# A change to a kernel

A Trainium2 kernel in Tile. Each change is traced through the code before it is run; then its result is given, and at the end why.

## The inputs

From the reference program:

~~~python
D_MODEL = 1024
BATCH = 1
SEQ = 1024
DEPTH = 1
DEC_BATCH = 8
DEC_SEQ = 1
PAST_LEN = 2048
PAGE_SIZE = 128
D_MIX = D_MODEL
D_RWKV = D_MIX // 2
D_ATTN = D_MIX - D_RWKV
HEAD_DIM = 64
H_RWKV = D_RWKV // HEAD_DIM
N_Q_HEADS = D_ATTN // HEAD_DIM
N_KV_HEADS = max(1, N_Q_HEADS // 4)
GQA_GROUP = N_Q_HEADS // N_KV_HEADS
D_KV = N_KV_HEADS * HEAD_DIM
D_DECAY_LORA = 32
D_AAA_LORA = 32
D_GATE_LORA = 96
D_SHIFT = 3 * D_RWKV + D_DECAY_LORA + D_AAA_LORA + D_GATE_LORA
D_IN_PROJ = D_SHIFT + D_ATTN + 2 * D_KV
WINDOW = 128
ATTN_BLOCK = 128
ROPE_DIM = HEAD_DIM // 4
ROPE_THETA = 500000.0
ATTN_SCALE = HEAD_DIM ** -0.5
D_FF = 4 * D_MODEL
RMS_EPS = 1e-6
LNX_EPS = 64e-5
NEG_INF = -1e30
kernel_name = 'hymba_rwkv7_swa_sink_decode_step'
_first_inputs = setup_inputs
~~~

The reference program's inputs, by name, type and shape:

~~~text
x_prompt: float32 [1, 1024, 1024]
x_sample: float32 [8, 1, 1024]
state_wkv: float32 [1, 8, 8, 64, 64]
state_shift: float32 [1, 8, 1, 1696]
cache_k_win: float32 [1, 8, 128, 2, 64]
cache_v_win: float32 [1, 8, 128, 2, 64]
norm_mix_w: float32 [1, 1024]
w_in: float32 [1, 1024, 2464]
mu_shift: float32 [1, 1696]
w0: float32 [1, 512]
w_decay_up: float32 [1, 32, 512]
a0: float32 [1, 512]
w_a_up: float32 [1, 32, 512]
w_g_up: float32 [1, 96, 512]
k_k: float32 [1, 512]
k_a: float32 [1, 512]
r_k: float32 [1, 8, 64]
ln_x_w: float32 [1, 512]
ln_x_b: float32 [1, 512]
q_norm_w: float32 [1, 64]
k_norm_w: float32 [1, 64]
sinks: float32 [1, 8]
w_out: float32 [1, 1024, 1024]
norm_ffn_w: float32 [1, 1024]
w_ffn_up: float32 [1, 1024, 4096]
w_ffn_down: float32 [1, 4096, 1024]
~~~

## The kernel

This version passes the check below. Parts that the changes do not touch are left out, as marked.

~~~python
import math
from contextlib import ExitStack
import numpy as np
import concourse.bacc as bacc
import concourse.bass as bass
import concourse.tile as tile
from concourse import mybir
from concourse.bass_utils import run_bass_kernel_spmd
F32 = mybir.dt.float32
F32R = mybir.dt.float32r
ALU = mybir.AluOpType
AF = mybir.ActivationFunctionType
AX = mybir.AxisListType
MUL, ADD, SUB, MAX, POW = ALU.mult, ALU.add, ALU.subtract, ALU.max, ALU.pow
NT = 1032
NP = 1024
NS = 8
# ... lines 18 to 23 stand in the diff
NEG = -1e30
CST = {}
def _consts():
    parts, off = [], 0
    def add(name, a):
        nonlocal off
        a = np.asarray(a, np.float32)
        b = np.zeros((128, a.shape[1]), np.float32)
        b[: a.shape[0]] = a
        CST[name] = (off, a.shape[1])
# ... lines 34 to 43 left out
        tt = np.arange(65)[None] - 1
# ... lines 45 to 52 left out
    x0 = np.broadcast_to(np.eye(16).reshape(1, 256), (64, 256))
# ... lines 54 to 85 left out
    d["w_out"] = tiles(g["w_out"][0])
    d["w_up"] = tiles(g["w_ffn_up"][0])
# ... lines 88 to 118 left out
    def half(v):
        return np.broadcast_to(v.reshape(v.shape[0], 8, 2, 32), (8, 8, 2, 32)).reshape(128, 32)
# ... lines 121 to 141 left out
    "o_vws": (8, 128, 128),
}
PAD = 0.03
HOT = 1
HOT0 = 0.3
# ... lines 147 to 157 stand in the diff
R = dict(s_back=2.73, s_X=5.89, s_solve=7.24, s_front=0, s_rest=7.46, s_evac=0.9, s_hprep=2.39, s_post=1.1, s_cons=0, s_w=0, s_wl=8.97, s_attn=5.31, s_dense=8.9, s_phase=7.89, mix_load=2.45, sample=5.62, decode=3.98, blocks=5.16, norm=3.48)
WIN = []
ENG = lambda nc: (nc.tensor, nc.vector, nc.scalar, nc.gpsimd, nc.sync)
def build(tc, A, stop=None):
    nc = tc.nc
    V, S, G, T, SP = nc.vector, nc.scalar, nc.gpsimd, nc.tensor, nc.sync
    PSUM = bass.MemoryType.PSUM
    es = ExitStack()
    def pool(name, side=None, space=None):
        kw = dict(reuse_waits="tile") if space is None else dict(space=space)
        if side:
            kw["side"] = side
# ... lines 170 to 198 stand in the diff
    def op(e, cost, outs, ins, fn, rows=None):
        return e, cost, names(outs), names(ins), fn, rows
    ticks, dmas, shape = {}, [0.0], [None]
    def finish(e, t, cost, rows):
        if e is SP:
            dmas[0] = max(t + 1.1, dmas[0]) + cost - 1.1
            return dmas[0]
        if e is T:
            first, last, active = rows
            if shape[0] != first:
# ... lines 209 to 216 left out
        e, cost, outs, ins = o[:4]
# ... lines 218 to 254 left out
    def size(a):
        n = 1
        for d in a.shape[1:]:
            n *= d
        return n
    def act(out, in_, func=AF.Copy, **kw):
        c = 0.05 if in_.name[0] == "p" else 0.1
        return op(S, c + size(out) / 1200 + 0.12 * ("accum_out" in kw) + 0.15 * hasattr(kw.get("scale"), "name") + 0.09 * hasattr(kw.get("bias"), "name"), [out] + ([kw["accum_out"]] if "accum_out" in kw else []),
                  [in_, kw.get("scale"), kw.get("bias")],
                  lambda: S.activation(out=out, in_=in_, func=func, **kw))
    def tt(e, out, a, b, o, more=0.0):
        c = 0.07 + size(out) / 960 if e is V else 0.1 + size(out) / 450 if o != POW else 0.25 + size(out) / 6
        return op(e, c + more, [out], [a, b], lambda: e.tensor_tensor(out=out, in0=a, in1=b, op=o), ports(out, a, b))
    def ts(e, out, a, s1, op0, s2=None, op1=None):
# ... lines 269 to 272 left out
    def stt(out, a, s, b, op0, op1):
        return op(V, (0.13 if hasattr(s, "name") else 0.07) + size(out) / 960, [out], [a, s, b],
                  lambda: V.scalar_tensor_tensor(out=out, in0=a, scalar=s, in1=b, op0=op0, op1=op1), ports(out, a, b))
# ... lines 276 to 288 left out
        t, free, now, first, active, outs, ins, fns = 0.0, {}, None, None, 0.0, [], [], []
# ... lines 290 to 317 left out
    def mm(out, lhsT, rhs, start=True, stop=True):
        return burst((out, lhsT, rhs, start, stop))
    def tr(out, in_, idn):
        return burst((out, in_, idn))
    def dma(out, in_):
        return op(SP, 1.1 + 4e-6 * out.shape[0] * size(out) / 0.36, [out], [in_], lambda: SP.dma_start(out, in_))
    def bc(ap, shape):
        return ap.to_broadcast(shape)
    streams, done = [], {}
    def spawn(rank, gen):
        streams.append([rank, gen, None, None])
# ... lines 329 to 343 left out
    HOLD = dict(d="s_evac", ffn="s_evac", e="s_attn", o="s_attn", a="s_front", y="s_rest")
# ... lines 345 to 392 left out
    own, held, free_at = {}, {}, [{} for _ in range(7)]
    def get(kind, shape, name):
        yield lambda on=HOLD.get(kind): held.get(kind, 0) < LIM[kind] and len(own) < 7
        i = min((i for i in range(7) if i not in own.values()), key=lambda i: max(free_at[i].values(), default=0.0))
        t = tl(pp_, shape, f"b{i}", 1, name)
        own[t.name] = i
        psums.add(t.name)
        kinds[t.name] = kind
        held[kind] = held.get(kind, 0) + 1
        return t
    def get2(kind, shape, name):
        yield lambda on=HOLD.get(kind): held.get(kind, 0) <= LIM[kind] - 2 and len(own) < 6
# ... lines 405 to 408 left out
    def put(t):
        i = own.pop(t.name)
        held[kinds[t.name]] -= 1
        free_at[i] = slot_use(t.name)
# ... lines 413 to 418 left out
    wp = es.enter_context(pool("w", "left"))
    rwc = es.enter_context(pool("rwc", "right"))
    hs_, rws, ats, rss, rfs = [ExitStack() for _ in range(5)]
    hp = hs_.enter_context(pool("h", "left"))
    xsp = es.enter_context(pool("xs", "right"))
    rp = rws.enter_context(pool("rw", "right"))
    ap_ = ats.enter_context(pool("attn", "right"))
    rsp = rss.enter_context(pool("rws", "right"))
    rf = rfs.enter_context(pool("rwf", "right"))
    x0 = [tl(rf, [128, 2, 256], t, b, "x0") for t, b in (("t", 2), ("t", 2), ("E2", 1), ("ff", 1))]
    XK = [x0[k // 2][:, k % 2, :] for k in range(8)] * 2
    def load_x():
        i = len(XK)
        if i < 64:
            c0, n = QS[i // 16]
# ... lines 434 to 441 stand in the diff
            else:
                late.append(dma(t, A[src]))
        return t
    for k in range(4):
        do(dma(x0[k], A["xT"][:, 2 * k:2 * k + 2, 0:256]))
    cst = persist(const, [128, sum(n for _, n in CST.values())], "cst", "cst", True)
    C = {k: cst[:, o:o + n] for k, (o, n) in CST.items()}
    ident = C["ident"]
    pf = persist(const, [128, PF["n"]], "pf", "pf", True)
    def par(n, i=0):
        return pf[:, PF[n] + i:PF[n] + i + 1]
# ... lines 453 to 456 left out
    W = []
    halves, raws, his = [], [], []
    def ffn_units():
        ups = [(g, f) for g in range(8) for f in range(4)]
        units = ups[:5]
        for g in range(8):
            units += [(g, None)] + ups[4 * g + 5:4 * g + 9]
        return units
    def w_list():
        for c in range(4):
            halves.extend((A[n][i], M) if M == 32 else (A[n][0, i], M) for i in range(2) for n, M in (("w_wl", 32), ("w_in", 128)))
            halves.extend((A["w_in"][m, i], 128) for m in list(range(1, 13)) + [17, 18, 13, 14, 15, 16] for i in range(2))
        w_out = [(A["w_out"][m, i], 128) for m in range(8) for i in range(2)]
        def ffn_w(units):
            for g, f in units:
                if f is None:
                    yield from [(A["w_down"][g, m], 128) for m in range(8)]
# ... lines 474 to 500 stand in the diff
        return W[j]
    evac = []
    def s_evac():
        i = 0
        while not done.get("last") or i < len(evac):
            yield lambda: len(evac) > i or done.get("last")
            if len(evac) > i:
                gen, ps = evac[i]
                for r in gen:
                    if r == "free":
# ... lines 511 to 525 left out
    def dense(M, n, x, consumer, last=None):
        ps = yield from get("d", [M, n], "ps_d")
        for i in range(2):
            hi, lo = yield from weights()
            for j in range(4):
                k = 4 * i + j
                yield lambda on="s_hprep" if x is HH.get(0) or not MX else "mix_load" if x in MX.values() else "norm": len(x) > k
                xh, xl = x[k]
                yield mm(ps, hi[:, j, :], xh, start=(k == 0), stop=False)
                yield mm(ps, hi[:, j, :], xl, start=False, stop=False)
                yield mm(ps, lo[:, j, :], xh, start=False, stop=(k == 7))
                if last is not None:
                    done["hk"] = 8 * last + k + 1
            done["w"] += 1
        evac.append((consumer(n, ps), ps))
    def split(hi, lo, src, e=None):
        yield act(hi, src)
        yield tt(e or V, lo, src, hi.bitcast(F32), SUB)
    def rms_rs(pl, ssq, n, name):
        nb = (n + 127) // 128
        pr = yield from get("f", [128, nb], "ps_" + name)
# ... lines 547 to 553 stand in the diff
        return rs
    def rms_bc(rs, n, name):
        pb = yield from get("f", [128, n], "pb_" + name)
        for b in range((n + 127) // 128):
            w = min(128, n - 128 * b)
            yield mm(pb[:, 128 * b:128 * b + w], bc(rs[:, b:b + 1], [128, 128]), ident[:, 128 - w:])
        return pb
    HH = {}
    def rs_first():
        evens = [tl(hp, [128, 256], t, 2, "sq0") for t in ("hf", "hf", "P", "P")]
# ... lines 564 to 575 left out
        rs = tl(hp, [128, 4], "rs", 2, "rs_m0")[:, :2]
# ... lines 577 to 584 left out
        ps = yield from get("y", [128, 256], "warm")
# ... lines 586 to 590 left out
        ssq = tl(hp, [128, n], "ssq")
# ... lines 592 to 601 left out
    def hprep(c):
        c0, n = QS[c]
        rs = yield from (ssq_rs(c) if c else rs_first())
        pb = yield from rms_bc(rs, n, f"m{c}")
# ... lines 606 to 612 left out
        def scaled(k):
            hf = tl(hp, [128, n], "hf", 2, "hf")
            yield stt(hf, XK[16 * c + 8 + k], par("norm_mix_w", k), pbs, MUL, MUL)
            if c or k < XR:
                yield from load_x()
            return hf
        nxt = yield from scaled(0)
        for k in range(8):
# ... lines 621 to 625 left out
            if k < 7:
                nxt = yield from scaled(k + 1)
# ... lines 628 to 630 left out
        if c == 0:
            put(pb)
# ... lines 633 to 636 left out
    dv = tl(rwc, [128, 14 + 4 * 6], name="dv")
    kk4 = pf[:, PF["k_k"]:PF["k_k"] + 4]
    ka4 = pf[:, PF["k_a"]:PF["k_a"] + 4]
    fp = tl(rwc, [128, 4, 4], name="fp")
# ... lines 641 to 649 stand in the diff
    ps9 = persist(rwc, [128, 20, 9], "ps9")
    mixs = persist(rwc, [128, 8, 8], "mixs")
    pcol = persist(rwc, [128, 14, 2], "pcol")
    qb = persist(rwc, [128, 8, 8], "qb")
    krs = persist(rwc, [128, 8], "krs")
# ... lines 655 to 685 left out
    TW, AL, GL, XQ = {}, {}, {}, {}
    def shifted(c, rows, mui, dst_fn, i9):
        def consumer(n, ps):
            i = len(post)
            yield lambda on="s_post": done.get("post", 0) > i - 2
            P = tl(hp, [128, 1 + n], "P", 2)[:rows]
            yield act(P[:, 1:], ps)
            post.append(rest(n, P))
# ... lines 694 to 706 left out
    def lora(c):
# ... lines 708 to 733 left out
        ps = []
        for M in (32, 128):
            ps.append((yield from get("d", [M, n], "ps_d")))
        for i in range(2):
            j0 = done.setdefault("w", 0)
            for j in range(4):
                k = 4 * i + j
                yield lambda on="s_hprep": len(HH[c]) > k
                xh, xl = HH[c][k]
                for t in range(2):
                    yield lambda on="s_wl": len(W) > j0 + t
                    hi, lo = W[j0 + t]
                    yield mm(ps[t], hi[:, j, :], xh, start=(k == 0), stop=False)
                    yield mm(ps[t], hi[:, j, :], xl, start=False, stop=False)
                    yield mm(ps[t], lo[:, j, :], xh, start=False, stop=(k == 7))
            done["w"] += 2
        for t in range(2):
            evac.append((cons_[t](n, ps[t]), ps[t]))
    def pairs(c):
        n = QS[c][1]
# ... lines 754 to 760 stand in the diff
                        yield stt(xq[:, i, :], P[:, 0:256], mu, a[:, 0:256], MUL, ADD)
                        done["x", d] = i
                    yield from dense(128, n, HH[c], shifted(c, 128, 2 + 4 * j + p, dst, 4 * j + p))
    def ctile(name, bufs=2):
        return tl(ap_, [128, 264], name, bufs)
    def head_rs(sq, n, name):
        nb = n // 128
        pr = yield from get("f", [128, 3, 2], "ps_" + name)
        for b in range(nb):
            yield mm(pr[:, b, :], sq[:, 128 * b:128 * b + 128], C["sel2"])
        if n % 128:
            yield mm(pr[:8, nb, :], sq[:, 128 * nb:128 * nb + 8], C["sel2"])
        rs = tl(ap_, [128, 3, 2], "hrs", 2)
# ... lines 774 to 788 left out
    KR, KS, VT, QT = {}, {}, {}, {}
    cons = []
# ... lines 791 to 802 left out
        yield lambda on="s_cons": done.get("cons", 0) > k - QB
    def kcons(c):
        def consumer(n, ps):
            yield from slot(6 * c)
            sq, kw = ctile("qsq", QB), ctile("qw", QB)
            yield act(sq[:, :n], ps, AF.Square)
            yield act(kw[:, :n], ps)
            cons.append(rest(n, sq, kw))
# ... lines 811 to 836 left out
        def consumer(n, ps):
            yield from slot(6 * c + 1)
            vw = ctile("qw", QB)
            yield act(vw[:, :n], ps)
            cons.append(rest(n, vw))
# ... lines 842 to 852 left out
        def consumer(n, ps):
            yield from slot(6 * c + 2 + qt)
            sq, qw = ctile("qsq", QB), ctile("qw", QB)
            yield act(sq[:, :n], ps, AF.Square)
            yield act(qw[:, :n], ps, AF.Copy, scale=par("q_w"))
            cons.append(rest(n, sq, qw))
# ... lines 859 to 885 left out
        st = tl(ap_, [128, 6, 2, 2], f"st{qt % 2}", 2)
# ... lines 887 to 957 left out
        pl, (sh, b) = (rsp if tag in ("Ms", "Xs", "xt") else rf, FT[tag]) if tag in FT else (rp, BT[tag])
# ... lines 959 to 988 left out
        tw, al, xq = TW[q], AL[q], XQ[d]
        xr, xk, xv = [xq[:, j:j + 4:3, :] for j in range(3)]
        U = [(u, p0 + u, slice(128 * (p0 + u), 128 * (p0 + u) + 128)) for u in range(2)]
# ... lines 992 to 995 left out
        yield act(sg, pz, AF.Tanh, scale=0.5)
# ... lines 997 to 1018 left out
        yield lambda on="s_post": done.get(("x", d), -1) >= 5
# ... lines 1020 to 1055 left out
        yield lambda on="s_back": d < 2 or done.get(("back", d - 2))
# ... lines 1057 to 1073 left out
        yield lambda on="s_rest": d < 2 or done.get(("tail", d - 2))
# ... lines 1075 to 1115 left out
        yield act(Y, pY, AF.Copy, scale=C["low16"])
# ... lines 1117 to 1156 left out
        py = PY[d] = yield from get("y", [128, 2, 2, 2, 64], "py")
        def yo(c, u, h):
            return py[hr[(c + h) % 2], u, c // 2, h, :]
        uh = [(u, h) for u in range(2) for h in range(2)]
# ... lines 1161 to 1194 left out
        p0, bv, py = 2 * dd, sets[d]["bv"], PY[d]
# ... lines 1196 to 1232 left out
    def tails():
# ... lines 1234 to 1236 left out
        ps = yield from get("f", [128, 2, 128], "ps_kw")
# ... lines 1238 to 1245 left out
        yield dma(A["o_kwp"], kwt[:, 0, :])
        yield dma(A["o_kws"][:, 127, :], kwt[:8, 1, :])
    def decode(sp):
        kc = tl(sp, [128, 8, 128], "kc", 1)
        vc = tl(sp, [128, 8, 128], name="vc")
        yield dma(kc, A["ck_f"])
        yield dma(vc, A["cv_t"])
        yield cp(G, kc[:, :, 0], krs)
        mr = yield from mr_get(256, "kv9")
# ... lines 1255 to 1261 stand in the diff
        vd = tl(dram, [8, 128], name="vd")
        yield dma(vd, kv9[0:8, 1, :])
        yield dma(vc[0:1, :, :], vd.unsqueeze(0))
        mr_put(mr)
        pss = yield from get("f", [128, 64], "ps_ss")
        for b in range(8):
            yield mm(pss[:, 8 * b:8 * b + 8], kc[:, b, :], qb[:, b, :])
        ss = tl(sp, [128, 64], "kc", 1, "ss")
# ... lines 1270 to 1281 left out
        yield act(sp_, psT, AF.Exp, scale=0.125, bias=sst[:, 1:2], accum_out=sst[:, 4:5])
# ... lines 1283 to 1300 left out
    def blocks(j, E, St, w, kk, z, bvec, v, kn, r, sa, y):
        ov = lambda t: bc(t.unsqueeze(1), [128, 4, 64])
        oi = lambda t: bc(t.unsqueeze(2), [128, 4, 64])
        for hf in range(j, 8, 2):
# ... lines 1305 to 1312 left out
            yield tt(E, St, St, w, ADD)
            yield dma(A["o_wkvs"][:, 256 * hf:256 * hf + 256], St.rearrange("p i j -> p (i j)"))
            yield tt(E, w, St, ov(r), MUL)
            yield red(y[:, sl], w, ADD)
# ... lines 1317 to 1323 stand in the diff
        pd = tl(dram, [3, 8, 512], name="pd")
        for j in (0, 1, 2, 4):
            p9t = tl(sp, [9, 4, 128], "p9t", 1)
            i0 = 0 if j < 4 else 2
            ps = yield from get("f", [9, 4, 128], "ps_9")
            for i in range(i0, 4):
                yield mm(ps[:, i, :], ps9[:, 4 * j + i, :], ident)
            yield cp(V, p9t[:, i0:4, :], ps[:, i0:4, :])
# ... lines 1332 to 1357 left out
        for _, o in six:
# ... lines 1359 to 1367 left out
        yield act(z, z, AF.Tanh, scale=0.5)
        yield ts(V, z, z, 0.5 * CW, MUL, 0.5 * CW, ADD)
        yield act(z, z, AF.Exp, scale=-1.0)
        yield tt(G, a, a, s1[:, 7, :], ADD)
        yield act(a, a, AF.Tanh, scale=0.5)
        yield ts(V, a, a, 0.5, MUL, 0.5, ADD)
        kk = s1[:, 1, :]
# ... lines 1375 to 1403 left out
        ps = yield from get("f", [128, 1], "ps_m")
# ... lines 1405 to 1411 left out
        ps = yield from get("f", [128, 1], "ps_v2")
# ... lines 1413 to 1420 left out
        ps = yield from get("f", [32, 128], "ps_ys")
        yield tr(ps, y, ident)
        pv = ps.rearrange("i (b k h x) -> i b k h x", b=8, k=4, h=2)
        for h in range(2):
            for x in range(2):
                o = 64 * h + 32 * x
                yield cp(V, mixs[o:o + 32, 0:4, :], pv[:, :, :, h, x].rearrange("i b k -> i k b"))
        put(ps)
# ... lines 1429 to 1472 stand in the diff
            if c0 + n > NP:
                yield cp(G, X1(c, k)[:, NP - c0:], mixs[:, k, :])
            t = mx_tiles(c, k)
            yield from split(*t, X1(c, k))
            mx.append(t)
            if k % 2:
                yield dma(x1[c][k // 2], A["xT"][:, k - 1:k + 1, c0:c0 + n])
    def out_proj(c):
        c0, n = QS[c]
        ssq = tl(bm[0], [128, 264], "ssq", 2)
        def consumer(m):
            def f(n, ps):
                xm = X1(c, m)
                yield tt(V, xm, ps, xm, ADD)
                if m == 0:
                    yield act(ssq[:, :n], xm, AF.Square)
                else:
                    s_ = tl(bm[0], [128, 264], "sqt", 2)[:, :n]
# ... lines 1491 to 1497 stand in the diff
        done["mixed", c] = True
    def norm(c, ssq):
        n = QS[c][1]
        rs = yield from rms_rs(bm[0], ssq, n, f"f{c}")
        pb = yield from rms_bc(rs, n, f"f{c}")
        def scaled(k):
            hf = yield from mr_get(n, "hf2")
            yield stt(hf, X1(c, k), par("norm_ffn_w", k), pb, MUL, MUL)
# ... lines 1506 to 1512 stand in the diff
            yield tt(V, lo, hf, hi.bitcast(F32), SUB)
# ... lines 1514 to 1519 stand in the diff
            if c >= 2:
                yield lambda on="s_front": done.get(("system", 2 * c - 3)) and (c < 3 or done.get(("tail", 1)))
            yield from pairs(c)
            yield from kvq(c)
            done["kvq", c] = True
        for c in range(4):
            yield lambda on="s_phase": done.get("acts", 0) > c and c in MX
# ... lines 1527 to 1538 stand in the diff
        for d in range(8):
            yield lambda on="s_back": done.get("init") == 2 and done.get("post", 0) >= 14 * (d // 2) + 2 and (d < 3 or done.get(("back", d - 3)))
            yield from front(d)
    def s_solve():
        for d in range(8):
            yield lambda on="s_front": done.get(("system", d))
            yield from solve(d)
        done["xs"] = True
    def s_X():
        for d in range(8):
            yield lambda on="s_solve": done.get(("xd", d)) and (d < 2 or done.get(("back", d - 2)))
# ... lines 1550 to 1558 left out
    def s_attn(par_):
        for c in range(4):
            for qt in range(par_, 4, 2):
                yield lambda on="s_cons": done.get(("q", c, qt))
                yield from attn(c, qt)
                done["attn", c, qt] = True
                done["at"] = done.get("at", 0) + 1
        yield lambda: done["at"] == 16
        if par_:
            yield from tails()
            done["attn", 4] = True
    def s_phase():
# ... lines 1571 to 1577 stand in the diff
        done["acts"] = 1
# ... lines 1579 to 1683 stand in the diff
    spawn(R["s_front"], s_front())
    spawn(R["s_rest"], s_rest())
    spawn(R["s_evac"], s_evac())
    spawn(R["s_hprep"], s_hprep())
    spawn(R["s_hprep"], s_init())
    spawn(99, s_warm())
    spawn(R["s_post"], s_post())
    spawn(R["s_cons"], s_cons())
# ... lines 1692 to 1705 left out
    A = {}
    for n, a in arrays.items():
        A[n] = nc.dram_tensor("in_" + n, a.shape, F32, kind="ExternalInput").ap()
    for n, s in OUTS.items():
        A[n] = nc.dram_tensor(n, s, F32, kind="ExternalOutput").ap()
# ... lines 1711 to 1715 left out
    wp = r["o_wkvp"].reshape(1, 1, 8, 64, 64).transpose(0, 1, 2, 4, 3)
# ... lines 1717 to 1728 left out
    return tuple(np.ascontiguousarray(o) for o in outs)
# ... lines 1730 to 1734 left out
~~~

## The check

Each version is built for the chip and then run in the instruction-level simulator with its race detector on. The run must end, and the outputs must be finite and agree with the reference within bounds. A version can fail by a data race, a semaphore race, a deadlock, NaN or inf, wrong values, a read of memory that it has not written, or a refusal by the build. The simulator fills memory that was never written with NaN and refuses most reads of bytes that still belong to an earlier tile. Tile gives a tile its slot at its first write; tiles of one tag take their slots in the order in which the code first writes them, while other ready work may be reordered; a deadlock over slots is found when the kernel is built. The race detector takes semaphore waits and drains, with what follows from them, as order. Queue order serves between TensorE's matmuls and transposes, except in the row-tile case below; on another engine it does not order a compute instruction's write after an earlier compute instruction's read, whatever the distance. It also counts as data races, when nothing orders them, two engines on one PSUM bank and 32-partition quadrant, reads included; two matmuls from different row tiles of one tiling mode into one bank and quadrant; and two Pool instructions in which different Q7 cores both read or both write the same 16 partitions, the cores being counted from each operand's start partition. A wait on an engine's compute instruction covers its earlier compute instructions. Most reads of SBUF or PSUM bytes last written under another tensor's name are refused, padding included.

## Change 1, to the kernel above

~~~diff
--- before.py
+++ after.py
@@ -18,6 +18,7 @@
 QS = [(0, 256), (256, 256), (512, 256), (768, 264)]
 NQ = 256
 PIECES = [(0, 388), (388, 388)]
+PW = 388
 CW = math.exp(-0.5)
 RMS_EPS = 1e-6
 LNX_EPS = 64e-5
@@ -147,11 +148,12 @@
 MR = 2
 TICK = 10.24 / 3
 SWITCH = 0.095
-GA = 7
-WR, WH, SM, XR, QB = 5, 3, 3, 3, 2
+GA = 3
+GB = 4
+WR, WH, SM, XR, QB = 4, 3, 3, 3, 2
 INH = 1
 DB = -0.5
-LIM = dict(x=1, d=3, ffn=4, e=4, o=1, f=2, a=4, y=1)
+LIM = dict(x=1, d=3, ffn=6, e=4, o=1, f=2, a=4, y=1)
 SLACK = 2
 GW = 1.09
 BOOST = dict(s_wl=2.5, s_w=2.5, mix_load=2.51, s_hprep=0.5, s_evac=0, s_post=0.1, s_phase=0, norm=0, s_dense=2.5, s_cons=2.5, s_back=2.5, decode=1.36, s_attn=1.56, sample=99, s_rest=0, s_X=99)
@@ -170,29 +172,47 @@
         return tc.tile_pool(name=name, bufs=1, **kw)
     busy = {V: 0.6, S: 0.6, G: 0.6, T: 0.6, SP: 0.6}
     wrote, used, slots = {}, {}, {}
-    def tl(pl, shape, tag=None, bufs=1, name=None, dtype=F32):
+    wide = {}
+    def tl(pl, shape, tag=None, bufs=1, name=None, dtype=F32, part=None):
         kw = dict(tag=tag, bufs=bufs) if tag else {}
         t = pl.tile(shape, dtype, name=name or tag, **kw)
+        if part:
+            wide[t.name] = size(t), part
         if tag:
             old = slots.setdefault((id(pl), tag), [])
             if len(old) == bufs:
-                used[t.name] = slot_use(old.pop(0))
+                u = slot_use(old.pop(0))
+                for n in subs(t.name):
+                    used[n] = dict(u)
             old.append(t.name)
         return t
-    def slot_use(n):
-        u = dict(used.get(n, {}))
-        if n in wrote:
-            u[wrote[n][1]] = max(u.get(wrote[n][1], 0.0), wrote[n][0])
+    def subs(n):
+        if n not in wide:
+            return [n]
+        row, part = wide[n]
+        return [f"{n}/{i}" for i in range(-(-row // part))]
+    def slot_use(name):
+        u = {}
+        for n in subs(name):
+            for e, t in used.get(n, {}).items():
+                u[e] = max(u.get(e, 0.0), t)
+            if n in wrote:
+                t, e = wrote[n]
+                u[e] = max(u.get(e, 0.0), t)
         return u
-    wide = {}
     def names(aps):
         out = []
         for a in aps:
             if not hasattr(a, "name"):
                 continue
             if a.name in wide:
-                o = a.offset
-                out += [f"{a.name}/{c}" for c in (1, 2, 3) if o < QS[c][0] + QS[c][1] - NQ and QS[c][0] - NQ < o + size(a)]
+                row, part = wide[a.name]
+                if hasattr(a, "ap"):
+                    i = a.offset % row
+                    j = i + sum((n - 1) * st for st, n in list(a.ap)[1:])
+                    out += [f"{a.name}/{q}" for q in range(i // part, j // part + 1)]
+                else:
+                    out += subs(a.name)
             else:
                 out.append(a.name)
         return out
@@ -434,8 +454,8 @@
             XK.append(tl(hp, [128, n], "xk", XR, "xk"))
             yield dma(XK[i], A["xT"][:, i % 8, c0:c0 + n])
     late = []
-    def persist(pl, shape, name, src=None, now=False):
-        t = tl(pl, shape, name=name)
+    def persist(pl, shape, name, src=None, now=False, tag=None):
+        t = tl(pl, shape, tag, 1, name)
         if src is not None:
             if now:
                 do(dma(t, A[src]))
@@ -474,27 +494,83 @@
                 else:
                     yield from [(A["w_up"][4 * g + f, i], 128) for i in range(2)]
         units = ffn_units()
-        cut = units.index((GA - 1, None)) + 1
-        halves.extend(w_out + list(ffn_w(units[:cut])) + 3 * w_out + list(ffn_w(units[cut:] + units)))
+        a, b = [units.index((g - 1, None)) + 1 for g in (GA, GB)]
+        halves.extend(w_out + list(ffn_w(units[:a])) + w_out + list(ffn_w(units[a:b])) + 2 * w_out + list(ffn_w(units[b:])))
+        for g in range(8):
+            for q in range(2):
+                sums = {}
+                for n in ("11", "22", "21", "12"):
+                    halves.append((A["w_up"][4 * g + 2 * q + int(n[0]) - 1, int(n[1]) - 1], (n, sums)))
+                if g and not q:
+                    halves.extend([(A["w_down"][g - 1, m], 128) for m in range(8)])
+        halves.extend([(A["w_down"][7, m], 128) for m in range(8)])
     def s_fetch():
         for j, (src, M) in enumerate(halves):
-            yield lambda on="s_wl": len(W) > j - WR
-            raw = tl(wp, [128, 4, M], "wr", WR, "wraw")
+            yield lambda on="s_wl": done.get("raw", 0) > j - WR
+            raw = tl(wp, [128, 4, M if isinstance(M, int) else 128], "wr", WR, "wraw")
             yield dma(raw, src)
             raws.append(raw)
     def s_w():
+        n = 0
         for j, (src, M) in enumerate(halves):
-            yield lambda on="s_dense": len(raws) > j and done.get("w", 0) > j - WH
-            hi = tl(wp, [128, 4, M], "wh", WH, "whi", F32R)
-            yield act(hi, raws[j])
-            his.append(hi)
+            yield lambda on="s_dense": len(raws) > j
+            if isinstance(M, int):
+                yield lambda on="s_dense": done.get("w", 0) > n - WH
+                yield from half(raws[j])
+                n += 1
+                continue
+            name, f = M
+            f[name] = raws[j]
+            if name in ("11", "22"):
+                yield lambda on="s_dense": done.get("w", 0) > n - WH
+                yield from half(raws[j])
+                n += 1
+            if name == "21":
+                yield lambda on="norm": done.get("T")
+                for t, a, b, o in (("s3", "11", "21", SUB), ("s1", "21", "22", ADD), ("s2", "s1", "11", SUB)):
+                    f[t] = extra(t, "w" + t)
+                    yield tt(G if busy[G] + 0.7 < busy[V] else V, f[t], f[a], f[b], o)
+                for t in ("s2", "s1", "s3"):
+                    yield lambda on="s_dense": done.get("w", 0) > n - WH
+                    yield from half(f[t])
+                    n += 1
+            if name == "12":
+                yield lambda on="s_dense": done.get("w", 0) > n - WH
+                yield from half(f["12"])
+                n += 1
+                f["s4"] = extra("s4", "ws4")
+                yield tt(G if busy[G] + 0.7 < busy[V] else V, f["s4"], f["12"], f["s2"], SUB)
+                yield lambda on="s_dense": done.get("w", 0) > n - WH
+                yield from half(f["s4"])
+                n += 1
+    def half(raw):
+        M = raw.shape[2]
+        hi = tl(wp, [128, 4, M], "wh", WH, "whi", F32R)
+        yield act(hi, raw)
+        his.append((hi, raw))
     def s_wl():
-        for j, (src, M) in enumerate(halves):
+        j, n = 0, len(halves) + 3 * 16
+        while j < n:
             yield lambda on="s_w": len(his) > j
-            lo = tl(wp, [128, 4, M], "wl", WH, "wlo", F32R)
+            hi, raw = his[j]
+            lo = tl(wp, [128, 4, raw.shape[2]], "wl", WH, "wlo", F32R)
             e = G if busy[G] + GW < busy[V] and not done.get("solving") else V
-            yield tt(e, lo, raws[j], his[j].bitcast(F32), SUB)
-            W.append((his[j], lo))
+            yield tt(e, lo, raw, hi.bitcast(F32), SUB)
+            W.append((hi, lo))
+            done["raw"] = freed(j)
+            j += 1
+    def freed(j):
+        if not fr:
+            r = 0
+            for i, (src, M) in enumerate(halves):
+                if isinstance(M, int):
+                    r += 1
+                    fr.append(r)
+                elif M[0] == "11":
+                    fr.extend([r + x for x in (0, 0, 3, 3, 3, 3, 4)])
+                    r += 4
+        return fr[j]
+    fr = []
     def weights():
         j = done.setdefault("w", 0)
         yield lambda on="s_wl": len(W) > j
@@ -547,7 +623,7 @@
         for b in range(nb):
             o = min(128 * b, n - 128)
             yield mm(pr[:, b:b + 1], ssq[:, o:o + 128], C["ones"])
-        rs = tl(pl, [128, 4], "rs", 2, "rs_" + name)[:, :nb]
+        rs = tl(pl, [128, 4], *(("rs", 2) if pl is hp else ("rsf", 4)), "rs_" + name)[:, :nb]
         yield ts(V, rs, pr, 1.0 / 1024, MUL, RMS_EPS, ADD)
         put(pr)
         yield tt(G, rs, rs, bc(pm, [128, nb]), POW)
@@ -641,9 +717,9 @@
     fsc = lambda j, p: fp[:, j, p:p + 1]
     fof = lambda j, p: fp[:, 2 + j, p:p + 1]
     nkk, ha0 = [lambda p, o=o: dv[:, o + p:o + p + 1] for o in (14, 30)]
-    wdec = tl(rwc, [98, 512], name="wdec", dtype=F32R)
-    wa = tl(rwc, [128, 512], name="wa", dtype=F32R)
-    wg = persist(rwc, [96, 512], "wg", "w_g")
+    wdec = tl(rwc, [98, 512], "wdec", 1, dtype=F32R)
+    wa = tl(rwc, [128, 512], "wa", 1, dtype=F32R)
+    wg = persist(rwc, [96, 512], "wg", "w_g", tag="wg")
     ssf = persist(rwc, [128, 2, 8], "ssf", "ssf")
     sinks = persist(rwc, [128, 8], "sinks", "sinks")
     sinks_s = persist(rwc, [64, 1], "sinks_s", "sinks_s")
@@ -754,7 +830,7 @@
         yield from lora(c)
         for d in (2 * c, 2 * c + 1):
             yield lambda on="s_front": d < 3 or done.get(("front", d - 3))
-            xq = XQ[d] = tl(xsp, [128, 6, 256], "xq", 3)
+            xq = XQ[d] = tl(xsp, [128, 6, 260], "xq", 3)[:, :, 0:256]
             for p in range(2 * d - 4 * c, 2 * d - 4 * c + 2):
                 for j in range(3):
                     def dst(n, P, a, mu, d=d, xq=xq, i=3 * (p % 2) + j):
@@ -1255,7 +1331,7 @@
         ps = yield from get("f", [9, 2, 128], "ps_t9kv")
         for j in range(2):
             yield mm(ps[:, j, :], ps9[:, 16 + j, :], ident)
-        kv9 = mr[:9].rearrange("p (j f) -> p j f", j=2)
+        kv9 = mr[0:9].rearrange("p (j f) -> p j f", j=2)
         yield cp(V, kv9, ps)
         put(ps)
         yield dma(A["o_vws"][:, 127, :], kv9[0:8, 1, :])
@@ -1317,7 +1393,7 @@
         done["blk"] = done.get("blk", 0) + 1
     def sample(sp):
         tw, al, gl = TW[3], AL[3], GL[3]
-        s1 = tl(sp, [128, 8, 64], name="s1")
+        s1 = tl(sp, [128, 8, 64], "s1", 1)
         yield dma(s1, A["sp1"])
         s2 = tl(sp, [128, 4, 32], name="s2")
         yield dma(s2, A["sp2"])
@@ -1429,44 +1505,35 @@
         done["sample"] = True
     bm, hl, x1 = [None], [], []
     def new_x1(c, p):
-        x1.append([tl(p, [128, 2, QS[c][1]], name=f"x1_{c}_{k}") for k in range(4)])
+        x1.append([tl(p, [128, 2, QS[c][1]], f"x{c}{k}", 1, f"x1_{c}_{k}") for k in range(4)])
     def new_act0():
-        p = es.enter_context(pool("act0", "left"))
-        hl.append([tuple(tl(p, [128, QS[0][1]], name=f"a{t}0_{k}", dtype=F32R) for t in "hl") for k in range(8)])
+        p = mxp[0] = es.enter_context(pool("act0", "left"))
+        h = [tl(p, [128, w, 260], f"h{i}", 1, dtype=F32R, part=260) for i, w in enumerate((6, 6, 4))]
+        hl.extend([h[k // 3][:, 2 * (k % 3) + j, 0:QS[0][1]] for j in range(2)] for k in range(8))
         new_x1(0, p)
-    def new_wide():
-        p = es.enter_context(pool("wide", "right"))
-        for k in range(8):
-            hw.append([tl(p, [128, NT - NQ], name=f"w{t}_{k}", dtype=F32R) for t in "hl"])
-            wide.update((t.name, 1) for t in hw[k])
-        new_x1(2, p)
-        new_x1(3, p)
-    hw, mxp = [], {}
+    mxp = {}
     def mx_tiles(c, k):
         if c == 0:
-            return hl[0][k]
-        return [tl(mxp[c], [128, 264], f"m{t}{k}", 1, "mx" + t, F32R)[:, :QS[c][1]] for t in "hl"]
-    def nh_tiles(c, k):
-        o, n = QS[c]
-        return hl[0][k] if c == 0 else [t[:, o - NQ:o - NQ + n] for t in hw[k]]
+            return hl[k]
+        i = 0 if c < 3 else 16
+        return [tl(mxp[c], [128, 264 if c == 1 else PW], f"T{i + 2 * k + j}", 1, "mx" + "hl"[j], F32R)[:, :QS[c][1]] for j in range(2)]
     def X1(c, k):
         return x1[c][k // 2][:, k % 2, :]
-    mrs_ = {}
+    mrs_, mrt = {}, []
     def mr_get(n, name):
         yield lambda: len(mrs_) < MR
-        i = min(i for i in range(MR) if i not in mrs_.values())
-        t = tl(bm[0], [128, 264], f"mr{i}", 1, name)
-        mrs_[t.name] = i
-        return t[:, :n]
+        i = min(i for i in range(MR) if i not in mrs_)
+        mrs_[i] = True
+        return mrt[0][:, i, :n]
     def mr_put(t):
-        del mrs_[t.name]
+        del mrs_[t.offset % (MR * 264) // 264]
     MX, NH = {}, {}
     def mix_load(c):
         c0, n = QS[c]
         mx = MX[c] = []
         yield lambda: c == 0 or len(MX[c - 1]) == 8
         if c == 3:
-            yield lambda: done.get("sample") and done.get("decode") and done.get(("mixed", 1))
+            yield lambda: done.get("sample") and done.get("decode")
         for k in range(0, 8, 2):
             yield dma(x1[c][k // 2][:, :, 0:256], mixd[c][:, k:k + 2, :])
         for k in range(8):
@@ -1491,7 +1558,7 @@
                     yield act(s_, xm, AF.Square)
                     yield tt(V, ssq[:, :n], ssq[:, :n], s_, ADD)
                 if m == 7:
-                    spawn(R["norm"], norm(c, ssq))
+                    spawn(R["norm"], norm(c, ssq) if c == 0 else scales(c, ssq))
             return f
         for m in range(8):
             yield from dense(128, n, MX[c], consumer(m))
@@ -1506,7 +1573,7 @@
             return hf
         nxt = yield from scaled(0)
         for k in range(8):
-            hf, (hi, lo) = nxt, nh_tiles(c, k)
+            hf, (hi, lo) = nxt, hl[k]
             yield act(hi, hf)
             if k < 7:
                 nxt = yield from scaled(k + 1)
@@ -1514,6 +1581,147 @@
             mr_put(hf)
             NH.setdefault(c, []).append((hi, lo))
         put(pb)
+    RS, TT = {}, {}
+    def scales(c, ssq):
+        RS[c] = yield from rms_rs(bm[0], ssq, QS[c][1], f"f{c}")
+        if c == 3:
+            yield lambda on="norm": len(RS) == 3
+            yield from tokens()
+    def extra(i, name, shape=(128, 4, 128)):
+        p, tag = {"s1": (bm[1], "s1"), "s2": (bm[1], "p9t"), "s3": (rwc, "wdec"), "s4": (rwc, "wa"), "s5": (rwc, "wg")}[i]
+        return tl(p, list(shape), tag, 1, name)
+    def either(cost):
+        return G if busy[G] + cost < busy[V] else V
+    def tokens():
+        pbs = []
+        for p in range(2):
+            pb = yield from get("f", [128, PW], "pb_t")
+            for c, o, i, w in cover(p):
+                n = QS[c][1]
+                for b in range((n + 127) // 128):
+                    a, e, t = max(o, 128 * b), min(o + w, 128 * b + 128, n), min(128 * b, n - 128)
+                    if a < e:
+                        yield mm(pb[:, i + a - o:i + e - o], bc(RS[c][:, b:b + 1], [128, 128]), ident[:, a - t:e - t])
+            pbs.append(pb)
+        def keep(t, k, src):
+            j = 2 * (4 * TN.index(t) + k)
+            hi, lo = [tl(mxp[2], [128, PW], f"T{j + i}", 1, "t" + "hl"[i], F32R) for i in range(2)]
+            yield act(hi, src)
+            yield tt(either(0.5), lo, src, hi.bitcast(F32), SUB)
+            TT[t, k] = hi, lo
+        for k in range(4):
+            def scaled(kk, p, i):
+                t = extra(i, "b", (128, PW))
+                for c, o, i, w in cover(p):
+                    yield stt(t[:, i:i + w], X1(c, kk)[:, o:o + w], par("norm_ffn_w", kk), pbs[p][:, i:i + w], MUL, MUL)
+                return t
+            b11 = yield from scaled(k, 0, "s1")
+            yield from keep("b11", k, b11)
+            b12 = yield from scaled(k, 1, "s2")
+            b22 = yield from scaled(k + 4, 1, "s4")
+            t3 = extra("s5", "t3", (128, PW))
+            yield tt(either(0.5), t3, b22, b12, SUB)
+            yield from keep("b22", k, b22)
+            yield tt(either(0.5), b12, b12, b11, SUB)
+            b21 = yield from scaled(k + 4, 0, "s3")
+            yield from keep("t3", k, t3)
+            yield from keep("b21", k, b21)
+            yield tt(either(0.5), b22, b22, b12, SUB)
+            yield from keep("t1", k, b12)
+            yield tt(either(0.5), b21, b21, b22, SUB)
+            yield from keep("t2", k, b22)
+            yield from keep("t4", k, b21)
+        for pb in pbs:
+            put(pb)
+        done["T"] = True
+    TN = ("b11", "b21", "b22", "t1", "t2", "t3", "t4")
+    taken = {}
+    def pair(g, q, U):
+        flags = {}
+        def bank():
+            return (yield from get("ffn", [128, PW], "ps_d"))
+        def product(ps, t, start=True):
+            hi, lo = yield from weights()
+            for k in range(4):
+                yield lambda on="norm": (t, k) in TT
+                xh, xl = TT[t, k]
+                yield burst((ps, hi[:, k, :], xh, start and k == 0, False, True))
+                yield burst((ps, hi[:, k, :], xl, False, False, True))
+                yield burst((ps, lo[:, k, :], xh, False, k == 3, True))
+            done["w"] += 1
+        def temp(i, name):
+            return tl(mxp[0], [128, PW], f"x0{i}", 1, name)
+        def copied(ps, i, name):
+            yield lambda on="s_evac": not taken.get(i)
+            taken[i] = i < 2
+            flags[name] = t = temp(i, name)
+            yield act(t, ps)
+            flags[name, 0] = True
+        def out(m, p, a, b, free, flag=None):
+            c = flags[a] if (m, p) == (1, 0) else temp(2 + p, "c")
+            yield tt(V, c, flags[a], b, ADD)
+            if m == 0:
+                taken[p] = False
+            if flag:
+                flags[flag] = True
+            for ps in free:
+                put(ps)
+            yield stt(c, c, 0.0, c, MAX, MUL)
+            i = 4 * g + 2 * q + m
+            if (g, 2 * q + m) not in U:
+                U[g, 2 * q + m] = hidden(i % 6)
+            uh, ul = U[g, 2 * q + m][p]
+            yield act(uh, c)
+            yield tt(either(0.5), ul, c, uh.bitcast(F32), SUB)
+            done["u", g, 2 * q + m, p] = True
+        a = yield from bank()
+        yield from product(a, "b11")
+        spawn(R["s_evac"], copied(a, 0, "p1"))
+        b = yield from bank()
+        yield from product(b, "t4")
+        yield lambda on="s_evac": flags.get(("p1", 0))
+        yield from product(a, "t2", False)
+        spawn(R["s_evac"], copied(a, 1, "u2"))
+        d = yield from bank()
+        yield from product(d, "t1")
+        yield lambda on="s_evac": flags.get(("u2", 0))
+        yield from product(a, "t3", False)
+        evac.append((copied(a, 2, "u3"), a))
+        evac.append((out(1, 1, "u3", d, [], "c22"), None))
+        evac.append((out(1, 0, "u3", b, [b]), None))
+        c = yield from bank()
+        yield from product(c, "b21")
+        evac.append((out(0, 0, "p1", c, [c]), None))
+        yield lambda on="s_evac": flags.get("c22")
+        yield from product(d, "b22", False)
+        evac.append((out(0, 1, "u2", d, [d]), None))
+    def hidden(i):
+        if i < 5:
+            p, tag, n = (xsp, "xq", 3) if i < 3 else (mxp[0], f"h{i - 3}", 1)
+            t = tl(p, [128, 4, 390], tag, n, "u", F32R, part=390)
+            return [[t[:, 2 * p + j, 0:PW] for j in range(2)] for p in range(2)]
+        t = tl(mxp[0], [128, 2, 390], "h2", 1, "u", F32R, part=390)
+        return [[t[:, j, 0:PW] for j in range(2)],
+                [tl(bm[0], [128, PW], "mr", 1, "u", F32R), tl(rwc, [128, PW], "wg", 1, "u", F32R)]]
+    def down(g, U):
+        for m in range(8):
+            hi, lo = yield from weights()
+            for p in range(2):
+                ps = yield from get("ffn", [128, PW], "ps_d")
+                for f in range(4):
+                    yield lambda on="s_evac": done.get(("u", g, f, p))
+                    uh, ul = U[g, f][p]
+                    yield mm(ps, hi[:, f, :], uh, start=(f == 0), stop=False)
+                    yield mm(ps, hi[:, f, :], ul, start=False, stop=False)
+                    yield mm(ps, lo[:, f, :], uh, start=False, stop=(f == 3))
+                evac.append((added(g, m, p, ps), ps))
+            done["w"] += 1
+    def added(g, m, p, ps):
+        for c, o, i, w in cover(p):
+            xm = X1(c, m)[:, o:o + w]
+            yield tt(V, xm, ps[:, i:i + w], xm, ADD)
+            if g == 7:
+                yield dma(A["o_y"][:, m, QS[c][0] + o:QS[c][0] + o + w], xm)
     def s_dense():
         for c in range(4):
             yield lambda on="s_hprep": c in HH
@@ -1527,12 +1735,19 @@
             yield from out_proj(c)
             if c == 0:
                 units = ffn_units()
-                cut = units.index((GA - 1, None)) + 1
+                a, b = [units.index((g - 1, None)) + 1 for g in (GA, GB)]
                 U = {}
-                yield from ffn(units[:cut], True, U)
-        yield from ffn(units[cut:], True, U)
-        yield lambda: done.get("up")
-        yield from ffn(units, False, {})
+                yield from ffn(units[:a], U)
+            if c == 1:
+                yield from ffn(units[a:b], U)
+        yield from ffn(units[b:], U)
+        U = {}
+        for g in range(8):
+            for q in range(2):
+                yield from pair(g, q, U)
+                if g and not q:
+                    yield from down(g - 1, U)
+        yield from down(7, U)
         done["last"] = True
     def s_front():
         yield from new_sets()
@@ -1571,7 +1786,9 @@
         yield lambda on="s_post": done.get(("kvq", 3)) and done.get("post", 0) == 56
         hs_.close()
         bm[0] = es.enter_context(pool("bm", "left"))
-        spawn(R["sample"], sample(es.enter_context(pool("smp", "left"))))
+        mrt.append(tl(bm[0], [128, MR, 264], "mr", 1, part=264))
+        bm.append(es.enter_context(pool("smp", "left")))
+        spawn(R["sample"], sample(bm[1]))
         yield lambda on="s_front": done.get(("front", 7))
         rfs.close()
         new_act0()
@@ -1579,105 +1796,69 @@
         spawn(R["mix_load"], mix_load(0))
         yield lambda on="s_solve": done.get("xs")
         rss.close()
-        yield lambda on="s_cons": done.get("cons") == 24
+        yield lambda on="s_attn": done.get(("attn", 4)) and done.get(("tail", 3))
+        ats.close()
         dec = ExitStack()
         spawn(R["decode"], decode(dec.enter_context(pool("dec", "right"))))
+        new_x1(1, es.enter_context(pool("act1", "left")))
+        m1 = ExitStack()
+        mxp[1] = m1.enter_context(pool("mx1", "left"))
+        done["acts"] = 2
+        spawn(R["mix_load"], mix_load(1))
         yield lambda on="decode": done.get("decode")
         dec.close()
-        yield lambda on="s_attn": done.get(("attn", 4)) and done.get(("tail", 3))
-        ats.close()
-        new_x1(1, es.enter_context(pool("act1", "left")))
-        m13 = ExitStack()
-        mxp[1] = mxp[3] = m13.enter_context(pool("mx13", "left"))
-        done["acts"] = 2
-        spawn(R["mix_load"], mix_load(1))
         yield lambda on="s_rest": done.get(("tail", 7))
         rws.close()
-        new_wide()
-        mxp[2] = m13.enter_context(pool("mx2", "left"))
+        yield lambda on="s_dense": done.get(("mixed", 1))
+        m1.close()
+        mxp[2] = mxp[3] = es.enter_context(pool("tok", "right"))
+        new_x1(2, mxp[2])
+        new_x1(3, mxp[2])
         spawn(R["mix_load"], mix_load(2))
         done["acts"] = 4
         spawn(R["mix_load"], mix_load(3))
-        yield lambda on="s_dense": done.get(("mixed", 3))
-        m13.close()
-        up.append(es.enter_context(pool("ffn", "right")))
-        done["up"] = True
-    up = []
     def cover(p):
         o, n = PIECES[p]
         for c in (1, 2, 3):
             a, b = max(o, QS[c][0] - NQ), min(o + n, QS[c][0] + QS[c][1] - NQ)
             if a < b:
                 yield c, a - QS[c][0] + NQ, a - o, b - a
-    def ffn(units, first, U):
-        kind = "d" if first else "ffn"
-        parts = [0] if first else [0, 1]
-        width = lambda p: QS[0][1] if first else PIECES[p][1]
-        def u_tiles(i, p):
-            if not first:
-                return [tl(up[0], [128, width(p)], f"{t}{p}", 5, t, F32R) for t in ("uh", "ul")]
-            if i % 3 == 0:
-                U["u"] = tl(xsp, [128, 6, 256], "xq", 3, "xu", F32R)
-            return [U["u"][:, 2 * (i % 3) + j, :] for j in range(2)]
-        def ucons(g, f, p):
+    def ffn(units, U):
+        n = QS[0][1]
+        def ucons(g, f):
             def consumer(n, ps):
-                uh, ul = U[g, f, p] = u_tiles(4 * g + f, p)
-                if first:
-                    r_ = u_ = tl(bm[0], [128, 264], "sqt", 2, "r")[:, :n]
-                else:
-                    r_, u_ = [tl(up[0], [128, n], t, 2) for t in ("r", "u")]
+                i = 4 * g + f
+                if i % 3 == 0:
+                    U["u"] = tl(xsp, [128, 6, 260], "xq", 3, "xu", F32R, part=260)
+                uh, ul = U[g, f] = [U["u"][:, 2 * (i % 3) + j, 0:n] for j in range(2)]
+                r_ = tl(bm[0], [128, 264], "sqt", 2, "r")[:, :n]
                 yield act(r_, ps, AF.Relu)
-                yield stt(u_, ps, 0.0, r_, MAX, MUL)
+                yield stt(r_, ps, 0.0, r_, MAX, MUL)
                 yield "free"
-                yield from split(uh, ul, u_)
-                done["u", g, f, p] = True
+                yield from split(uh, ul, r_)
+                done["u0", g, f] = True
             return consumer
-        def dcons(g, m, p):
-            def consumer(n, ps):
-                for c, o, i, w in [(0, 0, 0, n)] if first else cover(p):
-                    xm = X1(c, m)[:, o:o + w]
-                    yield tt(V, xm, ps[:, i:i + w], xm, ADD)
-                    if g == 7:
-                        yield dma(A["o_y"][:, m, QS[c][0] + o:QS[c][0] + o + w], xm)
-            return consumer
+        def dcons(g, m, ps):
+            xm = X1(0, m)
+            yield tt(V, xm, ps, xm, ADD)
+            if g == 7:
+                yield dma(A["o_y"][:, m, 0:n], xm)
         for g, f in units:
-            if f is None:
-                for m in range(8):
-                    hi, lo = yield from weights()
-                    for p in parts:
-                        n = width(p)
-                        ps = yield from get(kind, [128, n], "ps_d")
-                        for f in range(4):
-                            yield lambda on="s_evac": done.get(("u", g, f, p))
-                            uh, ul = U[g, f, p]
-                            yield mm(ps, hi[:, f, :], uh, start=(f == 0), stop=False)
-                            yield mm(ps, hi[:, f, :], ul, start=False, stop=False)
-                            yield mm(ps, lo[:, f, :], uh, start=False, stop=(f == 3))
-                        evac.append((dcons(g, m, p)(n, ps), ps))
-                    done["w"] += 1
-            elif first:
+            if f is not None:
                 yield lambda on="norm": 0 in NH
-                yield from dense(128, QS[0][1], NH[0], ucons(g, f, 0))
-            else:
-                w = []
-                for i in range(2):
-                    j = done["w"] + i
-                    yield lambda on="s_wl": len(W) > j
-                    w.append(W[j])
-                for p in parts:
-                    o, n = PIECES[p]
-                    cs = [c for c, *_ in cover(p)]
-                    ps = yield from get(kind, [128, n], "ps_d")
-                    for k in range(8):
-                        hi, lo = w[k // 4]
-                        j = k % 4
-                        yield lambda on="norm": all(len(NH.get(c, [])) > k for c in cs)
-                        xh, xl = [t[:, o:o + n] for t in hw[k]]
-                        yield mm(ps, hi[:, j, :], xh, start=(k == 0), stop=False)
-                        yield mm(ps, hi[:, j, :], xl, start=False, stop=False)
-                        yield mm(ps, lo[:, j, :], xh, start=False, stop=(k == 7))
-                    evac.append((ucons(g, f, p)(n, ps), ps))
-                done["w"] += 2
+                yield from dense(128, n, NH[0], ucons(g, f))
+                continue
+            for m in range(8):
+                hi, lo = yield from weights()
+                ps = yield from get("d", [128, n], "ps_d")
+                for f in range(4):
+                    yield lambda on="s_evac": done.get(("u0", g, f))
+                    uh, ul = U[g, f]
+                    yield mm(ps, hi[:, f, :], uh, start=(f == 0), stop=False)
+                    yield mm(ps, hi[:, f, :], ul, start=False, stop=False)
+                    yield mm(ps, lo[:, f, :], uh, start=False, stop=(f == 3))
+                evac.append((dcons(g, m, ps), ps))
+                done["w"] += 1
     spawn(R["s_back"], s_back())
     spawn(R["s_X"], s_X())
     spawn(R["s_solve"], s_solve())
~~~

### Trace

1. Hunks in order.
 - `PW = 388`. `GA`, `GB`, `WR` 5 to 4, `LIM["ffn"]` 6.
 - `tl`, `slot_use`, `subs` and `names`: cost-model bookkeeping per part.
 - `persist` takes a tag.
 - Weights: `halves` with quads, `s_fetch`, `s_w`, `half`, `s_wl`, `freed`; tags `wr`, `wh`, `wl`.
 - `rms_rs`: tag `rsf`, 4 slots.
 - Tags for `wdec`, `wa`, `wg`, `s1`. `xq` rows become 260.
 - `act0` tags `h0..h2` and `x00..x03`; `mr` becomes one tile; `T0..T55`.
 - `scales`, `tokens`, `pair`, `hidden`, `down`, `added`: a seven-product form of the up projection.
 - `s_dense` order, `s_phase` pool order, and an `ffn` for chunk 0 only.

2. Is the algebra right? Weights come as s3=A11-A21, s1=A21+A22, s2=s1-A11, s4=A12-s2. Tokens: `t3`=B22-B12, `b12` becomes T1=B12-B11, `b22` becomes T2=B22-T1, `b21` becomes B21-T2, which is minus the usual T4.
 - Bank a holds A11·B11, then adds s2·T2 (U2), then s3·T3 (U3).
 - c22=U3+s1·T1. c21=U3+A22·(B21-T2). c11=P1+A12·B21. c12=U2+s1·T1+s4·B22.
 - These four equal the plain products, signs included.

3. Does the weight order match? `s_w` emits 11, 22, s2, s1, s3, 12, s4. `pair` takes b11, t4, t2, t1, t3, b21, b22, which pair off correctly. `w_down[g-1]` follows quad (g,0), and `down(g - 1, U)` follows `pair(g,0)`. The earlier list (out, :a, out, a:b, two outs, b:) equals `s_dense`. The count `len(halves) + 3 * 16` gives seven entries for each of 16 quads.

4. Can `wr` with 4 slots deadlock or be overwritten? With quad base r, fetch r+3 needs `raw > r-1`, and raw is r, so all four load.
 - `freed` gives r, r, r+3, r+3, r+3, r+3, r+4. Fetch r+4 is emitted only after s2's `wl`. By then s3, s1 and s2 are already emitted.
 - Fetch r+7, over "12", needs raw r+4, after s4. Closed in both directions.

5. Do `s1..s4` get overwritten early? The next quad's "11" has index n0+7 at the earliest and so waits at least for `done["w"] > n0+4`, so s3's product at n0+4 is already emitted, and its `wl` with it. The `wh` rule `w > n - 3` leaves the slot of n-3 finished.

6. Tag sizes: s1 and p9t are 512 elements, as is [128,4,128]. `wdec`, `wa` and `wg` are 512 per partition, and their partition count does not change the slot. Their old contents serve the fronts, the tails and `sample`. `tokens` runs after `out_proj(3)`, which needs `MX[3]`, which waits for sample and decode. Every read of the old tiles is emitted earlier.

7. `T` tags: mx for c=2 uses 0..15 and c=3 uses 16..31, all 388 wide. The tokens use up to 2·27+1=55. `scales(3)` is spawned in the consumer of m=7, after every matmul on MX, so the slots can be released. `len(RS) == 3` holds with c=1,2,3. `rsf` has 4 slots for c=0..3, so none is recycled.

8. Broadcast of rs: piece 0 covers c1 0:256 and c2 0:132. Piece 1 covers c2 132:256 and c3 0:264, and 124+264=388. For c3, b=2: a=256, e=264, t=136, ident 120:128, and `rms_rs` used o=136 for that column. Each start clears bits, not data, and the ranges are disjoint, so earlier columns survive, as the Trainium skill's PSUM page states.

9. Accumulation resumed after a read: a is started at k=0 of b11, copied by ScalarE, then written with start False. Its bank is this tile's alone, so the bits remain set and the adds land. The same holds for d. `flags[("p1",0)]`, `("u2",0)` and `c22` place each read in code before the next matmul, and Tile orders the accesses.

10. PSUM budget: a pair holds a, b, d, c, at most 4 of the limit 6, with 7 banks overall. a, b, c and d are all put by evac. The `f` limit of 2 is met by the two `pb_t`, since all `rms_rs` banks are already put. A pair that holds a bank while waiting for TT blocks no token.

11. Temps on `x00..x03`: `copied` is spawned outside `evac`, so can x1_0 still have pending adds? Bank kind d holds at most 3, so only m=5,6,7 may be pending, touching x02 and x03. `p1` and `u2` take x00 and x01. u3 and c go through `evac`, behind those adds. `taken` keeps p1 and u2 until `out(0,·)` has read them. Closed.

12. `hidden`: xq is 6·260=1560 and 4·390=1560. h0 and h1 are 1560; h2 is 1040 against 780; mr is 528 and wg 512, against 388. Index order of first writes is 1,0,3,2,5,4,7,6. Tiles 7 and 6 reuse g=0's xq slots after `down(0)`, which precedes `pair(1,1)`. 9 and 8 reuse g=0's. 11 and 10 reuse g=1's after `down(1)`. The last, 31 and 30 (i%6 = 1, 0), reuse 25 and 24 of g=6, after `down(6)`. No cycle.

13. Pools: left order is const, w, bm, smp, act0, act1, mx1, and mx1 is closed from the top. Right is rw, dec, close, close, tok. Tok holds 56·1568+8192+8448=104,448 bytes, each 1552-byte tile being padded to a multiple of 32. Other visible large parts are w 20,480, act0 24,832, act1 8,192 and xs 18,720. The smp, rwc and const totals are left out, so the sum cannot be formed; the risk stays open.

14. Left-out lines matter twice. `burst` receives six-element tuples, and `evac` entries carry `None` as bank. The existing "free" path implies some way of skipping a second put. Neither is decided by printed lines.

15. Operands: `tt(V, c, flags[a], b, ADD)` has one PSUM input. The G operations touch SBUF only, from partition 0. Width 388 fits one bank. `mr_put` recovers i from offset 264·i. `added` updates X1 only after `down`, which needs T, so `tokens` read X1 unchanged.

16. Forecast: no fault follows from the printed lines. The riskiest new access is the resumed accumulation in bank a after its ScalarE copy, closed by `yield lambda on="s_evac": flags.get(("p1", 0))` and the still-set bits. What remains is space and the hidden `burst` form.

Verdict before the run: it passes the check (chance of passing: 77 in 100).

### Result

The version passed the check.

## Why change 1 passed

A near version deadlocked:

~~~text
DeadlockException: Deadlock detected!
Tile wraw_14284 (needed by I-14285, InstDMACopy from kernel.py::343) is waiting for a slot of tag 'wr' of pool 'w' (bufs=4); all of that tag's slots are held by wraw_14128, wraw_14195, wraw_14197, wraw_14199.
Tile p1_14212 (needed by I-14219, InstActivation from kernel.py::284) is waiting for a slot of tag 'x00' of pool 'act0' (bufs=1); all of that tag's slots are held by p1_14056.
If the tiles on a line above must be live at the same time, raise bufs= for their tag or give some of them another tag.
  line 1908, in kernel: nc = make(arrays)
  line 1887, in make: with tile.TileContext(nc, schedule_with_timeline_sim=True) as tc:
~~~

From that version to this one:

~~~diff
--- before.py
+++ after.py
@@ -1636,4 +1636,5 @@
         done["T"] = True
     TN = ("b11", "b21", "b22", "t1", "t2", "t3", "t4")
+    taken = {}
     def pair(g, q, U):
         flags = {}
@@ -1652,4 +1653,6 @@
             return tl(mxp[0], [128, PW], f"x0{i}", 1, name)
         def copied(ps, i, name):
+            yield lambda on="s_evac": not taken.get(i)
+            taken[i] = i < 2
             flags[name] = t = temp(i, name)
             yield act(t, ps)
@@ -1658,4 +1661,6 @@
             c = flags[a] if (m, p) == (1, 0) else temp(2 + p, "c")
             yield tt(V, c, flags[a], b, ADD)
+            if m == 0:
+                taken[p] = False
             if flag:
                 flags[flag] = True
~~~

The easiest break is tag `x00`, which has one slot and holds `p1` of every pair. `copied` for `p1` and `u2` is spawned as its own stream, while their readers, `out(0, 0, "p1", c, [c])` and `out(0, 1, "u2", d, [d])`, queue in `evac`. The gate on `c22` covers only the first add of a pair, so the next pair's `b11` can be emitted, and its `p1` copied, before the old `p1` is read.

In this version `yield lambda on="s_evac": not taken.get(i)` holds that copy, and `taken[p] = False` follows the reading `tt`. The near version lacks both: `p1_14212` (I-14219) waits for `x00`, still held by `p1_14056`.

The message names no closing pair. Likely the new `act(t, ps)` stood on ScalarE ahead of an `act(uh, c)` that VectorE work before the old reader needed. The `wr` line, `wraw_14284` behind four held slots, is likely a consequence, with raw weights waiting on readers behind the same queues.

The deciding rule, which fits the message: a one-slot tag is free only after its old tile's last use, so where the engines issue in a fixed order, as under `manual_schedule` here, that use must not depend on work queued behind the new write. The seven-product algebra and the raw-weight release counts in `freed` also hold.

On a chip. No chip run of this version is shown, and a pass in the simulator leaves that open.

The trace in hindsight. The forecast was right. Step 11 decided it: it asked about `x00` and `x01` and closed on "`taken` keeps p1 and u2 until `out(0,·)` has read them", the line the near version lacks. It did not describe the queue cycle that would follow without it. Step 16 ranks the resumed accumulation in bank a as riskiest instead; the near version's failure lay in the temp slots. Step 13 left the space total open and step 14 the six-element `burst` tuples and the `None` banks in `evac`, both on left-out lines; the pass settles them for the build and the simulator.

To carry over. When a one-slot temporary is written by a separately spawned stream and read from a queue of deferred consumers, check that the next write is emitted only after the previous tile's last read, across iterations as well as within one.
